# A change to a kernel

A Trainium2 kernel in Tile for eight cores. Each change is traced through the code before it is run; then its result is given, and at the end why.

## The reference

~~~python
import jax, jax.numpy as jnp
from jax import lax
import numpy as np
D_MODEL = 1024
BATCH = 1
SEQ = 256
DEPTH = 2
D_MIX = D_MODEL
CONV_CH = D_MIX // 2
SGU_CH = D_MIX - CONV_CH
CONV_GROUPS = 8
SGU_HEADS = 4
SGU_HEAD_DIM = SGU_CH // SGU_HEADS
CONV_WIDTH = 31
CHUNK = 128
D_IN = 2 * CONV_CH + 2 * SGU_CH
D_FF = 2816
N_EXPERTS = 8
TOP_K = 2
N_DENSE = (DEPTH + 1) // 2
N_MOE = DEPTH // 2
EPS = 1e-6
kernel_name = "hybrid_conv_gmlp_moe_block"
def rms_norm(x, g):
    xf = x.astype(jnp.float32)
    y = xf * lax.rsqrt(jnp.mean(xf * xf, axis=-1, keepdims=True) + EPS)
    return (y * g.astype(jnp.float32)).astype(x.dtype)
def group_layer_norm(x, n_groups, g, b):
    shp = x.shape
    xf = x.astype(jnp.float32).reshape(shp[:-1] + (n_groups, shp[-1] // n_groups))
    mu = jnp.mean(xf, axis=-1, keepdims=True)
    var = jnp.mean(jnp.square(xf - mu), axis=-1, keepdims=True)
    y = ((xf - mu) * lax.rsqrt(var + EPS)).reshape(shp)
    return (y * g.astype(jnp.float32) + b.astype(jnp.float32)).astype(x.dtype)
def causal_depthwise_conv(c, w, b):
    y = lax.conv_general_dilated(
        c, w, window_strides=(1,), padding=[(CONV_WIDTH - 1, 0)],
        dimension_numbers=('NWC', 'WIO', 'NWC'), feature_group_count=c.shape[-1])
    return y + b
def hybrid_mixer(h, w_in, conv_w, conv_b, conv_ng, conv_nb, sgu_ng, sgu_nb, sgu_w, sgu_b, w_out):
    B, S, _ = h.shape
    z = jnp.einsum('bsd,de->bse', h, w_in)
    a, gate, u, v = jnp.split(z, [CONV_CH, 2 * CONV_CH, 2 * CONV_CH + SGU_CH], axis=-1)
    c = a * jax.nn.sigmoid(gate)
    c = causal_depthwise_conv(c, conv_w, conv_b)
    c = jax.nn.silu(group_layer_norm(c, CONV_GROUPS, conv_ng, conv_nb))
    u = jax.nn.gelu(u, approximate=False)
    v = group_layer_norm(jax.nn.gelu(v, approximate=False), SGU_HEADS, sgu_ng, sgu_nb)
    n_chunks = S // CHUNK
    vc = v.reshape(B, n_chunks, CHUNK, SGU_HEADS, SGU_HEAD_DIM)
    mask = jnp.tril(jnp.ones((CHUNK, CHUNK), dtype=bool))
    ws = jnp.where(mask[None], sgu_w, jnp.zeros((), sgu_w.dtype))
    sp = jnp.einsum('hts,bnshd->bnthd', ws, vc) + jnp.transpose(sgu_b)[None, None, :, :, None]
    g_out = u * sp.reshape(B, S, SGU_CH)
    y = jnp.concatenate([c, g_out], axis=-1)
    return jnp.einsum('bse,ed->bsd', y, w_out)
def swiglu(h, wg, wu, wd):
    return jnp.einsum('...f,fd->...d', jax.nn.silu(h @ wg) * (h @ wu), wd)
def moe_swiglu(h, router, wg, wu, wd):
    B, S, D = h.shape
    ht = h.reshape(B * S, D)
    logits = jnp.einsum('td,de->te', ht, router).astype(jnp.float32)
    top_vals, top_idx = lax.top_k(logits, TOP_K)
    gates = jax.nn.softmax(top_vals, axis=-1)
    dense_gate = jnp.sum(jax.nn.one_hot(top_idx, N_EXPERTS, dtype=jnp.float32) * gates[..., None], axis=1)
    dense_gate = dense_gate.astype(h.dtype)
    out = jnp.zeros_like(ht)
    for e in range(N_EXPERTS):
        out = out + dense_gate[:, e:e + 1] * swiglu(ht, wg[e], wu[e], wd[e])
    return out.reshape(B, S, D)
def setup_float32(seed: int = 0) -> dict:
    key = jax.random.key(0)
    ks = jax.random.split(key, 24)
    nrm = lambda k, shp, s: jax.random.normal(k, shp, jnp.float32) * s
    L = DEPTH
    return {
        "x": nrm(ks[0], (BATCH, SEQ, D_MODEL), 1.0),
        "norm_mix": 1.0 + nrm(ks[1], (L, D_MODEL), 0.05),
        "w_in": nrm(ks[2], (L, D_MODEL, D_IN), D_MODEL ** -0.5),
        "conv_w": nrm(ks[3], (L, CONV_WIDTH, 1, CONV_CH), CONV_WIDTH ** -0.5),
        "conv_b": nrm(ks[4], (L, CONV_CH), 0.02),
        "conv_ng": 1.0 + nrm(ks[5], (L, CONV_CH), 0.05),
        "conv_nb": nrm(ks[6], (L, CONV_CH), 0.02),
        "sgu_ng": 1.0 + nrm(ks[7], (L, SGU_CH), 0.05),
        "sgu_nb": nrm(ks[8], (L, SGU_CH), 0.02),
        "sgu_w": nrm(ks[9], (L, SGU_HEADS, CHUNK, CHUNK), CHUNK ** -0.5),
        "sgu_b": 1.0 + nrm(ks[10], (L, SGU_HEADS, CHUNK), 0.1),
        "w_out": nrm(ks[11], (L, D_MIX, D_MODEL), D_MIX ** -0.5),
        "norm_ffn": 1.0 + nrm(ks[12], (L, D_MODEL), 0.05),
        "ffn_wg": nrm(ks[13], (N_DENSE, D_MODEL, D_FF), D_MODEL ** -0.5),
        "ffn_wu": nrm(ks[14], (N_DENSE, D_MODEL, D_FF), D_MODEL ** -0.5),
        "ffn_wd": nrm(ks[15], (N_DENSE, D_FF, D_MODEL), D_FF ** -0.5),
        "moe_router": nrm(ks[16], (N_MOE, D_MODEL, N_EXPERTS), D_MODEL ** -0.5),
        "moe_wg": nrm(ks[17], (N_MOE, N_EXPERTS, D_MODEL, D_FF), D_MODEL ** -0.5),
        "moe_wu": nrm(ks[18], (N_MOE, N_EXPERTS, D_MODEL, D_FF), D_MODEL ** -0.5),
        "moe_wd": nrm(ks[19], (N_MOE, N_EXPERTS, D_FF, D_MODEL), D_FF ** -0.5),
        "norm_final": 1.0 + nrm(ks[20], (D_MODEL,), 0.05),
    }
def reference_float32(x, norm_mix, w_in, conv_w, conv_b, conv_ng, conv_nb, sgu_ng, sgu_nb, sgu_w, sgu_b,
              w_out, norm_ffn, ffn_wg, ffn_wu, ffn_wd, moe_router, moe_wg, moe_wu, moe_wd, norm_final):
    for l in range(DEPTH):
        h = rms_norm(x, norm_mix[l])
        x = x + hybrid_mixer(h, w_in[l], conv_w[l], conv_b[l], conv_ng[l], conv_nb[l],
                             sgu_ng[l], sgu_nb[l], sgu_w[l], sgu_b[l], w_out[l])
        h = rms_norm(x, norm_ffn[l])
        i = l // 2
        if l % 2 == 0:
            x = x + swiglu(h, ffn_wg[i], ffn_wu[i], ffn_wd[i])
        else:
            x = x + moe_swiglu(h, moe_router[i], moe_wg[i], moe_wu[i], moe_wd[i])
    return rms_norm(x, norm_final)
_drawn_inputs = setup_float32
def setup_float32(seed=0):
    import zlib
    import numpy as np
    out = dict(_drawn_inputs(seed))
    spreads = {}
    factors = {'conv_nb': 3.632, 'sgu_nb': 3.929}
    for name, (base, spread) in spreads.items():
        noise = np.random.default_rng([zlib.crc32(name.encode()), seed]).standard_normal(out[name].shape)
        drawn = base * np.exp(spread * noise) if base else spread * noise
        out[name] = __import__('jax').numpy.asarray(drawn.astype(out[name].dtype))
    for name, factor in factors.items():
        out[name] = (out[name] * factor).astype(out[name].dtype)
    return out
def setup_inputs():
    return {k: jnp.asarray(v).astype(jnp.bfloat16) for k, v in setup_float32(0).items()}
def reference(**inputs):
    out = reference_float32(**{k: v.astype(jnp.float32) for k, v in inputs.items()})
    return jax.tree.map(lambda v: v.astype(jnp.bfloat16), out)
~~~

## The kernel

This version passes the check below. Parts that the changes do not touch are left out, as marked.

~~~python
import numpy as np
import concourse.bass as bass
from concourse import mybir
from concourse.masks import make_identity, make_upper_triangular
BF = mybir.dt.bfloat16
F32 = mybir.dt.float32
I32 = mybir.dt.int32
U32 = mybir.dt.uint32
AF = mybir.ActivationFunctionType
OP = mybir.AluOpType
G = [list(range(8))]
EPS = 1e-6
# ... lines 13 to 36 left out
def _body(tc, ins, outs):
    nc = tc.nc
    ET = mybir.EngineType
    sy, ac, ve, pe, gp = nc.sync, nc.scalar, nc.vector, nc.tensor, nc.gpsimd
    with tc.sbuf_pool(name="const", bufs=1) as cp, tc.sbuf_pool(name="wk", bufs=1) as wk, \
            tc.sbuf_pool(name="wt", bufs=1) as wt, tc.psum_pool(name="ps", bufs=4) as pp, tc.psum_pool(name="pg", bufs=1) as gpool:
        def ps(dt=F32):
            n = 512 if dt == F32 else 1024
            return pp.tile([128, n], dt, name="b")
        gbk = [gpool.tile([128, 512], F32, name=f"g{j}") for j in range(4)]
        gps = [gbk[j // 2][:, (j % 2) * 256:(j % 2) * 256 + 256] for j in range(8)]
        xin = wk.tile([128, 2, 1024], BF, name="xin", tag="A")
# ... lines 49 to 51 left out
        vpid = ve.partition_id()
        voff = (vpid % 2) * 64
# ... lines 54 to 56 left out
        def load_win(l, after=None, v=None):
# ... lines 58 to 62 left out
            for lo, col, m in parts if v is None else parts[3:] if v else parts[:3]:
                d = sy.dma_start(out=w[:, :, lo:lo + m], in_=src[:, :, bass.ds(col, m)])
# ... lines 65 to 67 left out
        def load_wou(l, after=None):
            wo = wt.tile([128, 1024], BF, name=f"wou{l}", tag="wou")
            wou.append(wo)
            d = sy.dma_start(out=wo[0:64, :], in_=ins["w_out"][l][bass.ds(pid * 64, 64), :])
            if after is not None:
                gate(d, after)
            sy.dma_start(out=wo[64:128, :], in_=ins["w_out"][l][bass.ds(pid * 64 + 512, 64), :])
# ... lines 75 to 81 left out
        epst = cp.tile([128, 1], F32, name="epst")
        ve.memset(epst[:], EPS)
        cwv = ins["conv_w"][:].rearrange("l j o c -> l j (o c)")
        pn = wk.tile([16, 128], BF, name="pn", tag="mcs")
        ac.dma_start(out=pn[:], in_=ins["norm_mix"][:].rearrange("l (k p) -> (l k) p", p=128))
        ac.activation(dmy[:, 0:1], dmy[:, 1:2], AF.Abs_reciprocal_sqrt)
        ac.dma_start(out=pv[32:63, 0:64], in_=cwv[0])
        ac.dma_start(out=pv[32:47, 64:128], in_=cwv[0, 16:31])
        ac.dma_start(out=pv[16:18, 0:64], in_=ins["conv_b"][:])
# ... lines 91 to 93 left out
        xow = [wk.tile([32, 512], BF, name=f"xow{x}", tag=f"pay{x}") for x in range(2)]
# ... lines 95 to 100 left out
        sy.dma_start(out=snb[:], in_=ins["sgu_nb"][:].rearrange("(o l) d -> o l d", o=1).broadcast_to([128, 2, 64]))
# ... lines 102 to 113 left out
        for x in range(2):
            sy.dma_start(out=xow[x][:], in_=ins["x"][0][bass.ds(pid * 32, 32), x * 512:(x + 1) * 512])
# ... lines 116 to 124 left out
        idn = cp.tile([128, 128], BF, name="idn")
        make_identity(nc, idn[:])
        one = cp.tile([128, 128], BF, name="one")
        gp.memset(one[:], 1.0)
        idf = cp.tile([128, 128], F32, name="idf")
        make_identity(nc, idf[:])
# ... lines 131 to 136 left out
        for h in range(2):
            gp.affine_select(out=cen[64 * h:64 * h + 64, :], in_=cen[64 * h:64 * h + 64, :], compare_op=OP.not_equal,
# ... lines 139 to 141 left out
        om = cp.tile([128, 128], BF, name="om")
        gp.memset(om[:], 1.0 / 1024)
        upi = cp.tile([128, 128], BF, name="upi")
        make_upper_triangular(nc, upi[:], 1.0, diag=True)
        ups = cp.tile([128, 128], BF, name="ups")
        make_upper_triangular(nc, ups[:], 1.0, diag=False)
# ... lines 148 to 151 left out
        cnti = cp.tile([1, 4], I32, name="cnti")
        def table(f):
            ac.activation(dmy[:, 0:1], dmy[:, 1:2], f)
        def warm(n, bank=0):
            for _ in range(n):
                pe.matmul(gps[bank].rearrange("p (a b) -> p a b", a=2), lhsT=idn[:],
                          rhs=idn[:].unsqueeze(1).broadcast_to([128, 2, 128]), start=True, stop=True)
        moe_q = []
        wgs, wus, wds = ins["moe_wg"][0], ins["moe_wu"][0], ins["moe_wd"][0]
        for e in range(2):
            hv = [(0, 704), (704, 1408)]
            order = [(k, h) for k in range(8) for h in hv] if e == 0 else [(k, h) for h in hv for k in range(8)]
            for k, (c0, c1) in order:
                moe_q.append((0.546, mwg[e][:, k, c0:c1], wgs[e][k * 128:(k + 1) * 128, c0:c1]))
                moe_q.append((0.546, mwu[e][:, k, c0:c1], wus[e][k * 128:(k + 1) * 128, c0:c1]))
# ... lines 167 to 169 left out
                    n = min(st, 11 - q)
                    moe_q.append((0.794 * n * (c[1] - c[0]) / 1024, (e, q, c), wds[e][q * 128:(q + n) * 128, c[0]:c[1]].rearrange("(k p) d -> p k d", p=128)))
        def feed(t, after=None):
            first = True
            while moe_q and t >= moe_q[0][0]:
                cost, dst, src = moe_q.pop(0)
                t -= cost
                if isinstance(dst, tuple):
                    e, q, c = dst
                    if e == 1 and q // 3 >= len(mwd[1]):
                        mwd[1].append(wt.tile([128, 3, 1024], BF, name=f"mwd1_{q // 3}", tag=("wg0", "wu0", "wd0", "mwd1_3")[q // 3]))
                    dst = mwd[e][q // 3][:, q % 3:q % 3 + src.shape[1], c[0]:c[1]]
                d = sy.dma_start(out=dst, in_=src)
                if after is not None and first:
                    gate(d, after)
                first = False
        def evac(i, out, in_):
# ... lines 187 to 198 stand in the diff
            tg = {"b": "ag0", "d": "ag1"}[name]
            al = [wk.tile([128, 8, 128], BF, name=f"ag{name}{x}", tag=f"{tg}{x}") for x in "AB"]
            with tc.collective(replica_groups=G, shared_outs=[r[:] for r in al], sems=2, stream=name) as cc:
                inc = []
                for x in range(2):
                    if kmajor:
                        dst = al[x][:].rearrange("p r f -> p (r f)").rearrange("p (k n) -> p k n", k=4)
                        inc.append(cc.remote_dma_broadcast_einops(dst, mine[x][:].rearrange("p (k t) -> p k t", t=32), remote_sem=cc.sems[x], repeat="R p k t -> S p k (R t)"))
                    else:
                        inc.append(cc.remote_dma_broadcast_einops(al[x][:], mine[x][:], remote_sem=cc.sems[x], repeat="R p f -> S p R f"))
# ... lines 209 to 247 stand in the diff
        def evac_bank(j, sv):
            last[0] = evac(j, sv[j // 2][:, 2 * (j % 2):2 * (j % 2) + 2], gbk[j][:].rearrange("p (i s t) -> p i s t", i=2, t=32))
        def mixer(l, hT, hC, R=None, r0=None):
            w = win[l]
            pg, pau = ps(), ps()
            pvs = [ps(), ps()]
            def mm_g(k):
                pe.matmul(pg[0:64, 0:256], lhsT=w[:, k, 128:192], rhs=hT(k), start=(k == 0), stop=(k == 7))
            def mm_au(k):
                pe.matmul(pau[:, 0:256], lhsT=w[:, k, 0:128], rhs=hT(k), start=(k == 0), stop=(k == 7))
            def mm_v(k, n):
                pe.matmul(pvs[n][:, 0:128], lhsT=hC(k, n), rhs=w[:, k, 192:320], start=(k == 0), stop=(k == 7))
            th = wk.tile([64, 256], F32, name=f"th{l}", tag="mA")
            vg = wk.tile([128, 2, 128], F32, name=f"vg{l}", tag="mB")
            if R is not None:
                for k in range(4):
                    mm_g(k)
                pR = R()
# ... lines 266 to 269 left out
                ve.tensor_tensor(out=pgR[:], in0=pg[0:64, 0:256], in1=Rb[0:64, :], op=OP.mult)
                ac.activation(th[:], pgR[:], AF.Tanh, scale=0.5)
# ... lines 272 to 275 left out
                for n in range(2):
                    for k in range(8):
                        mm_v(k, n)
                    ac.activation(vg[:, n, :], pvs[n][:, 0:128], AF.Gelu, scale=r0[:, n:n + 1])
            else:
# ... lines 281 to 286 left out
                ac.activation(th[:], pg[0:64, 0:256], AF.Tanh, scale=0.5)
                for k in range(4, 8):
                    mm_au(k)
                for n in range(2):
                    for k in range(8):
                        mm_v(k, n)
                    ac.activation(vg[:, n, :], pvs[n][:, 0:128], AF.Gelu)
            ug = wk.tile([128, 256], F32, name=f"ug{l}", tag="mC")
            if R is not None:
                th2 = wk.tile([64, 256], F32, name="th2", tag="mD")
                ve.scalar_tensor_tensor(out=th2[:], in0=th[:], scalar=1.0, in1=Rb[0:64, :], op0=OP.add, op1=OP.mult)
                for t0, t1 in ((0, 136), (136, 256)):
                    ve.tensor_tensor(out=cpad[0:64, 30 + t0:30 + t1], in0=th2[:, t0:t1], in1=pau[0:64, t0:t1], op=OP.mult)
                    ve.tensor_tensor(out=cpad[64:128, 14 + t0:14 + t1], in0=th2[:, t0:t1], in1=pau[0:64, t0:t1], op=OP.mult)
                ve.tensor_tensor(out=ug[64:128, :], in0=pau[64:128, 0:256], in1=Rb[64:128, :], op=OP.mult)
                ac.activation(ug[64:128, :], ug[64:128, :], AF.Gelu)
                wst0()
                bc0()
            else:
                for t0, t1 in ((0, 136), (136, 256)):
                    ve.scalar_tensor_tensor(out=cpad[0:64, 30 + t0:30 + t1], in0=th[:, t0:t1], scalar=1.0, in1=pau[0:64, t0:t1], op0=OP.add, op1=OP.mult)
                    ve.scalar_tensor_tensor(out=cpad[64:128, 14 + t0:14 + t1], in0=th[:, t0:t1], scalar=1.0, in1=pau[0:64, t0:t1], op0=OP.add, op1=OP.mult)
                ac.activation(ug[64:128, :], pau[64:128, 0:256], AF.Gelu)
            table(AF.Abs_reciprocal_sqrt)
            pc = ps()
# ... lines 312 to 322 left out
            ac.activation(rv[:], mv[:, :, 1], AF.Abs_reciprocal_sqrt, bias=epst[:])
            sq = wk.tile([64, 256], BF, name=f"csq{l}", tag="mcs")
            ac.activation(sq[:], pc[0:64, 0:256], AF.Square, bias=bc[l][:])
            for n in range(2):
                ve.tensor_scalar(out=vh[:, n, :], in0=vg[:, n, bass.ds(voff, 64)], scalar1=mv[:, n, 0:1], scalar2=rv[:, n:n + 1], op0=OP.subtract, op1=OP.mult)
            if R is not None:
                post_conv()
            psp = ps()
            yT = wk.tile([128, 256], BF, name=f"yT{l}", tag="myT")
            pvv = ps()
            pe.matmul(pvv[0:64, 0:256], lhsT=o64[:], rhs=sq[:], start=True, stop=True)
            for n in range(2):
                pe.matmul(psp[64:128, n * 128:(n + 1) * 128], lhsT=vh[:, n, :], rhs=wsT[l][:], start=True, stop=True)
            warm((12, 13)[l])
            rc = wk.tile([64, 256], F32, name=f"rc{l}", tag="mA")
            ac.activation(rc[:], pvv[0:64, 0:256], AF.Abs_reciprocal_sqrt, bias=epst[0:64, :])
            t2 = wk.tile([128, 2, 128], F32, name=f"t2{l}", tag="mB")
            ve.scalar_tensor_tensor(out=t2[64:128], in0=psp[64:128, 0:256].rearrange("p (n t) -> p n t", n=2),
                                    scalar=par2[64:128, 24 + l:25 + l], in1=Bt[l][64:128, :].unsqueeze(1).broadcast_to([64, 2, 128]),
                                    op0=OP.mult, op1=OP.add)
            ve.tensor_tensor(out=yT[64:128, :], in0=t2[64:128].rearrange("p n t -> p (n t)"), in1=ug[64:128, :], op=OP.mult)
            tt = wk.tile([64, 256], F32, name=f"tt{l}", tag="mD")
            ve.scalar_tensor_tensor(out=tt[:], in0=pc[0:64, 0:256], scalar=bc[l][:], in1=rc[:], op0=OP.add, op1=OP.mult)
            ac.activation(yT[0:64, :], tt[:], AF.Silu, bias=par2[0:64, 26 + l:27 + l], scale=par2[0:64, 24 + l:25 + l])
            send, sv = send_tile(f"m{l}")
            for j in range(4):
                for i in range(2):
                    pe.matmul(bank(j, i), lhsT=wou[l][:, (2 * j + i) * 128:(2 * j + i + 1) * 128], rhs=yT[:], start=True, stop=True)
                evac_bank(j, sv)
            table(AF.Abs_reciprocal_sqrt)
            return send
        warm(4)
        ssq = wk.tile([128, 2], F32, name="ssq")
        junk = wk.tile([128, 2, 1024], BF, name="junk", tag="B")
        for c in range(2):
            ac.activation(junk[:, c, :], xin[:, c, :], AF.Square, accum_out=ssq[:, c:c + 1])
        r0 = wk.tile([128, 2], F32, name="r0")
        ac.activation(r0[:], ssq[:], AF.Abs_reciprocal_sqrt, bias=epst[:], scale=1.0 / 1024)
        table(AF.Gelu)
        par = cp.tile([128, 64], F32, name="par")
        par2 = cp.tile([128, 64], F32, name="par2")
        gffn = [par2[:, 0:8], par2[:, 8:16]]
        gfin = par2[:, 16:24]
        hT0 = wk.tile([128, 8, 256], BF, name="hT0", tag="C")
        parn = cp.tile([128, 16], F32, name="parn")
        gmix = [parn[:, 0:8], parn[:, 8:16]]
        ppn = gps[6].bitcast(BF)
        pe.transpose(ppn[:, 0:16], pn[:], idn[0:16, 0:16])
        ve.tensor_copy(parn[:], ppn[:, 0:16])
        for c in range(2):
            for x in range(2):
                p = ps(BF)
                for k in range(4):
                    pe.transpose(p[:, k * 128:(k + 1) * 128], xin[:, c, (4 * x + k) * 128:(4 * x + k + 1) * 128], idn[:])
                ve.tensor_tensor(out=hT0[:, 4 * x:4 * x + 4, c * 128:(c + 1) * 128], in0=p[:, 0:512].rearrange("p (k t) -> p k t", k=4),
                                 in1=gmix[0][:, 4 * x:4 * x + 4].unsqueeze(2).broadcast_to([128, 4, 128]), op=OP.mult)
        ppv = gps[2].bitcast(BF)
        pe.transpose(ppv[:, 0:64], pv[:], idn[0:64, 0:64])
        dg = wk.tile([128, 2, 128], F32, name="dg", tag="nxg")
        for n in range(2):
            ve.tensor_scalar(out=dg[:, n, :], in0=idn[:], scalar1=r0[:, n:n + 1], scalar2=None, op0=OP.mult)
        ve.tensor_copy(par[:], ppv[:, 0:64])
        warm(4)
# ... lines 386 to 389 left out
        def build_cw(l):
            eng = gp
            eng.tensor_tensor(out=cw[l][:], in0=cen[:].unsqueeze(1).broadcast_to([128, 16, 64]),
                              in1=(par, par2)[l][:, 32:48].unsqueeze(2).broadcast_to([128, 16, 64]), op=OP.mult)
# ... lines 394 to 396 left out
        def consts0(l):
# ... lines 398 to 400 left out
            return lambda: ve.tensor_tensor(out=bc[l][:], in0=par[0:64, 16 + l:17 + l], in1=pb[0:64, 0:1], op=OP.subtract)
        def consts1(l):
            pt = gps[2].bitcast(BF)
            pe.transpose(pt[:, 0:128], sgw[:, l, :], idn[:])
            return lambda: ve.tensor_tensor(out=wsT[l][:], in0=pt[:, 0:128], in1=upi[:], op=OP.mult)
        def consts2(l):
            pB = gps[3]
            pe.matmul(pB[64:128, 0:128], lhsT=snb[:, l, :], rhs=wsT[l][:], start=True, stop=False)
            pe.matmul(pB[64:128, 0:128], lhsT=one[0:1, 0:64], rhs=sgb[0:1, l, :], start=False, stop=True)
# ... lines 410 to 417 left out
        def post_conv():
            consts2(0)
            ppw = gps[6].bitcast(BF)
            pe.transpose(ppw[:, 0:64], pw[:], idn[0:64, 0:64])
            ve.tensor_copy(par2[:], ppw[:, 0:64])
        feed(1.1)
        send = mixer(0, lambda k: hT0[:, k, :], lambda k, n: hT0[:, k, n * 128:(n + 1) * 128], R=bcast_r, r0=r0)
        recv = a2a(send, "a")
        pxo = ps(BF)
        for k in range(8):
            pe.transpose(pxo[:, k * 32:(k + 1) * 32], xow[k // 4][:, (k % 4) * 128:(k % 4) * 128 + 128], idn[0:32, 0:32])
        xT = wk.tile([128, 256], F32, name="xT0", tag="xn0")
        ve.tensor_copy(xT[:], pxo[:, 0:256])
        rtf = cp.tile([128, 8, 8], F32, name="rtf")
        prt = gps[4].bitcast(BF)
        for e in range(8):
            pe.transpose(prt[:, e * 8:(e + 1) * 8], rtr[:, :, e], idn[0:8, 0:8])
        ve.tensor_copy(rtf[:], prt[:, 0:64].rearrange("p (e k) -> p k e", e=8))
        pr = residual(xT)
# ... lines 437 to 443 stand in the diff
        a1 = [t[:].rearrange("p s (k t) -> p k s t", t=32) for t in ag1]
        load_win(1, last[0], True)
        load_wou(1)
        feed(7.7)
        bc1 = consts0(1)
        wst1 = consts1(1)
        bc1()
        wst1()
        warm(8)
        act = wk.tile([128, 3, 256], BF, name="act0", tag="C")
        kk = [128, 128, 96]
        def gu(f, pq, k0, k1):
            m = kk[f]
            for u, wsrc in enumerate((wg0, wu0)):
                for k in range(k0, k1):
                    pe.matmul(pq[u][0:m, 0:256], lhsT=wsrc[:, k, f * 128:f * 128 + m], rhs=a1[k // 4][:, k % 4], start=(k == 0), stop=(k == 7))
        def glu(f, pq):
            m = kk[f]
            sg = wk.tile([128, 256], F32, name=f"sg{f}", tag=f"sgm{f}")
            ac.activation(sg[0:m, :], pq[0][0:m, 0:256], AF.Silu)
            ve.tensor_tensor(out=act[0:m, f, :], in0=sg[0:m, :], in1=pq[1][0:m, 0:256], op=OP.mult)
        pq = [[ps(), ps()], [ps(), ps()], [gbk[2], gbk[3]]]
# ... lines 466 to 473 left out
        send, sv = send_tile("f")
        fl = ps()
# ... lines 476 to 479 left out
            for q in range(2):
                down(j, 0, q)
        for j in range(4):
            for q in range(2 if j < 2 else 0, 3):
                down(j, 0, q)
            if j == 3:
                ac.copy(sv[1][:, 2], bank(3, 0).rearrange("p (s t) -> p s t", t=32))
            for q in range(3):
                down(j, 1, q)
            if j == 3:
                last[0] = ac.copy(sv[1][:, 3], fl[:, 0:256].rearrange("p (s t) -> p s t", t=32))
            if j < 3:
                evac_bank(j, sv)
        table(AF.Abs_reciprocal_sqrt)
        recv = a2a(send, "c")
        feed(2.8, last[0])
# ... lines 496 to 502 stand in the diff
        feed(10.7, last[0])
        consts2(1)
        warm(12)
        a2v = [t[:].rearrange("p r f -> p (r f)").rearrange("p (k n) -> p k n", k=4) for t in a2]
        send = mixer(1, lambda k: a2v[k // 4][:, k % 4], lambda k, n: a2v[k // 4][:, k % 4, n * 128:(n + 1) * 128])
        recv = a2a(send, "e")
# ... lines 509 to 574 stand in the diff
        def load_shapes(i, engines):
            for eng, et in engines:
                _, v = nc.values_load_multi_w_load_instructions(cnt[0:1, i:i + 2], engines=(et,), min_val=1, max_val=256,
                                                                skip_runtime_bounds_check_because="a count of 0/1 flags over 256 tokens, clamped from below when written")
                eng.move_shape([eng.shape_register(i), eng.shape_register(i + 1)], [[(1, v[0])], [(1, v[1])]])
                if i == 2 and eng is pe:
                    eng.move_shape([eng.shape_register(6), eng.shape_register(7)], [[(1, (v[0] + 1) // 2)], [(1, (v[1] + 1) // 2)]])
                    for e in range(2):
                        nE[(eng, "t2", e)] = eng.shape_register(6 + e)
                for e in range(2):
                    nE[(eng, e) if i == 0 else (eng, "b2", e)] = eng.shape_register(i + e)
        def build_p(e):
            for c in range(2):
                ve.tensor_scalar(out=P[:, c, e, :], in0=iot[:], scalar1=po[:, 2 * c + e:2 * c + e + 1], scalar2=mf[:, c, e:e + 1], op0=OP.is_equal, op1=OP.mult)
        build_p(0)
        load_shapes(0, ((pe, ET.PE), (ac, ET.Activation), (ve, ET.DVE)))
        hse = [wk.tile([128, 8, 256], BF, name="hs0", tag="A"), wk.tile([128, 8, 256], BF, name="hs1", tag="B")]
# ... lines 592 to 599 left out
        def dyn_copy(i, e, out, in_):
            if i % 2 == 0:
                ve.tensor_copy(out.shape_from_register(nE[(ve, e)]), in_.shape_from_register(nE[(ve, e)]))
            else:
                ac.activation(out.shape_from_register(nE[(ac, e)]), in_.shape_from_register(nE[(ac, e)]), AF.Copy)
        def gather(e):
            r = nE[(pe, e)]
            for j in range(4):
                p = ps()
                for i in range(2):
                    k = 2 * j + i
                    for c in range(2):
                        pe.matmul(p[:, i * 256:(i + 1) * 256].shape_from_register(r), lhsT=hall[k // 4][:, c, (k % 4) * 128:(k % 4) * 128 + 128],
                                  rhs=P[:, c, e, :].shape_from_register(r), start=(c == 0), stop=(c == 1))
                for i in range(2):
                    dyn_copy(i, e, hse[e][:, 2 * j + i, :], p[:, i * 256:(i + 1) * 256])
        aTs = [wk.tile([128, 11, 256], BF, name=f"aT{e}", tag="C" if e == 0 else "Cx") for e in range(1)]
        def gate_up(e, f, aT):
            r = nE[(pe, e)]
            p = [gps[2 * (f % 4)], gps[2 * (f % 4) + 1]]
            for u, wsrc in enumerate((mwg[e], mwu[e])):
                for k in range(8):
                    pe.matmul(p[u].shape_from_register(r), lhsT=wsrc[:, k, f * 128:(f + 1) * 128],
                              rhs=hse[e][:, k, :].shape_from_register(r), start=(k == 0), stop=(k == 7))
            sg = sgt[f % 3]
            ac.activation(sg[:].shape_from_register(nE[(ac, e)]), p[0].shape_from_register(nE[(ac, e)]), AF.Silu)
# ... lines 626 to 631 stand in the diff
        def build_g():
            for e in range(2):
                p = ps(BF)
                for b in range(2):
                    for c in range(2):
                        pe.transpose(p[:, b * 256 + c * 128:b * 256 + c * 128 + 128], PG[:, c, e, b * 128:(b + 1) * 128], idn[:])
                for b in range(2):
                    evac(b, Gm[:, e, b, :].rearrange("p (q c) -> p c q", c=2), p[:, b * 256:(b + 1) * 256].rearrange("p (c q) -> p c q", c=2))
        def down_j(e, aT, yd, j, split=None):
            r = nE[(pe, e)]
            for i in range(2):
                k = 2 * j + i
                o = split[i] if split else bank(j, i)
                for f in range(11):
                    pe.matmul(o.shape_from_register(r), lhsT=mwd[e][f // 3][:, f % 3, k * 128:(k + 1) * 128],
                              rhs=aT[:, f, :].shape_from_register(r), start=(f == 0), stop=(f == 10))
                if split:
                    evac(i + 1, yd[:, k, :], o)
            if not split:
                evac(j, yd[:, 2 * j:2 * j + 2, :], gbk[j][:].rearrange("p (i t) -> p i t", i=2))
        def slotmajor(e, j, yd):
            for b in range(2):
                p = ps(BF)
                for i in range(2):
                    o, w = p[:, i * 128:(i + 1) * 128], idn[:]
# ... lines 657 to 662 left out
                else:
                    r = nE[(ac, "b2", e)]
                    ac.activation(o.shape_from_register(r), q.shape_from_register(r), AF.Copy)
        def comb(e, b, o, k, first, last):
# ... lines 667 to 670 left out
            pe.matmul(o, lhsT=ys[e][b][:, k * 128:(k + 1) * 128], rhs=q, start=first, stop=last)
        def comb_k(o, k):
            comb(0, 0, o, k, True, False)
            comb(0, 1, o, k, False, False)
            comb(1, 0, o, k, False, False)
            comb(1, 1, o, k, False, True)
# ... lines 677 to 679 left out
        ve.tensor_scalar(out=n2[:], in0=po[0:1, 4:6], scalar1=128.5, scalar2=255.0, op0=OP.is_gt, op1=OP.mult)
        ve.tensor_scalar(out=cnt[0:1, 2:4], in0=n2[:], scalar1=1.0, scalar2=None, op0=OP.add)
        aT = aTs[0]
        for f in range(11):
            gate_up(0, f, aT)
            if f == 1:
                build_pg()
            if f == 6:
                build_g()
        gather(1)
        yd0 = wk.tile([128, 8, 256], BF, name="yd0", tag="A")
        for j in range(4):
            down_j(0, aT, yd0, j)
        load_shapes(2, ((pe, ET.PE), (ac, ET.Activation)))
        aT = wk.tile([128, 11, 256], BF, name="aT1", tag="C")
        for f in range(11):
            gate_up(1, f, aT)
            if 1 <= f <= 4:
# ... lines 698 to 710 stand in the diff
                      rhs=aT[:, f, :].shape_from_register(r1), start=start, stop=(f == 10))
        oA = [gbk[0], gbk[1], gbk[2], gbk[3], pz[0], pz[1]]
        o3 = pz[2:4]
        def down_3(f0, f1):
            for f in range(f0, f1):
                for i in range(2):
                    down_f(f, 6 + i, o3[i][:, 0:256], f == 0)
        def slot_j(j, bk):
            p = bk[:].bitcast(BF)
            for b in range(2):
                for i in range(2):
                    o, w = p[:, b * 256 + i * 128:b * 256 + (i + 1) * 128], idn[:]
                    if b == 1:
                        o, w = (t.shape_from_register(nE[(pe, "t2", 1)]) for t in (o, w))
                    pe.matmul(o, lhsT=yd1[:, 2 * j + i, b * 128:(b + 1) * 128], rhs=w, is_transpose=True, start=True, stop=True)
            ve.tensor_copy(ys[1][0][:, j * 256:(j + 1) * 256], p[:, 0:256])
            r = nE[(ac, "b2", 1)]
            ac.activation(ys[1][1][:, j * 256:(j + 1) * 256].shape_from_register(r), p[:, 256:512].shape_from_register(r), AF.Copy)
        for f in range(11):
            for k in range(6):
                down_f(f, k, oA[k][:, 0:256], f == 0)
        for k in range(6):
            dyn_copy(k, 1, yd1[:, k, :], oA[k][:, 0:256])
        down_3(0, 6)
        slot_j(0, gbk[0])
        slot_j(1, gbk[1])
# ... lines 737 to 763 stand in the diff
                cc.wait_inc(cc.sems[x], inc[x], acquire=[fall[x][:]])
        for x in range(2):
            (sy, ac)[x].dma_start(out=outs[0][0].rearrange("(q c) d -> q c d", c=2)[:, :, x * 512:(x + 1) * 512], in_=fall[x][:])
~~~

## The check

Each version is built for the chip and then run in the instruction-level simulator with its race detector on. The run must end, and the outputs must be finite and agree with the reference within bounds. A version can fail by a data race, a semaphore race, a deadlock, NaN or inf, wrong values, a read of memory that it has not written, or a refusal by the build. The simulator fills memory that was never written with NaN and refuses most reads of bytes that still belong to an earlier tile. Tile gives a tile its slot at its first write; tiles of one tag take their slots in the order in which the code first writes them, while other ready work may be reordered; a deadlock over slots is found when the kernel is built. The race detector takes semaphore waits and drains, with what follows from them, as order. Queue order serves between TensorE's matmuls and transposes, except in the row-tile case below; on another engine it does not order a compute instruction's write after an earlier compute instruction's read, whatever the distance. It also counts as data races, when nothing orders them, two engines on one PSUM bank and 32-partition quadrant, reads included; two matmuls from different row tiles of one tiling mode into one bank and quadrant; and two Pool instructions in which different Q7 cores both read or both write the same 16 partitions, the cores being counted from each operand's start partition. A wait on an engine's compute instruction covers its earlier compute instructions. Most reads of SBUF or PSUM bytes last written under another tensor's name are refused, padding included.

## Change 1, to the kernel above

~~~diff
--- before.py
+++ after.py
@@ -187,12 +187,15 @@
             if i % 2 == 0:
                 return ve.tensor_copy(out, in_)
             return ac.copy(out, in_)
-        def a2a(send, name, K=4):
+        HALF = ((0, 4), (4, 8))
+        THIRD = ((0, 4), (4, 6), (6, 8))
+        def a2a(send, name, cuts=HALF):
             tg = {"a": "recv0", "c": "recv1", "e": "recv0", "z": "recv1"}[name]
-            recv = [wk.tile([128, 8, 32 * m], BF, name=f"recv{name}{x}", tag=f"{tg}{x}") for x, m in (("A", K), ("B", 8 - K))]
-            with tc.collective(replica_groups=G, shared_outs=[r[:] for r in recv], sems=2, stream=name) as cc:
-                inc = [cc.remote_dma_broadcast_einops(recv[x][:], send[x][:], remote_sem=cc.sems[x], rearrange="R p S f -> S p R f") for x in range(2)]
-                for x in range(2):
+            recv = [wk.tile([128, 8, 32 * (k1 - k0)], BF, name=f"recv{name}{x}", tag=f"{tg}{x}") for x, (k0, k1) in zip("ABC", cuts)]
+            n = len(cuts)
+            with tc.collective(replica_groups=G, shared_outs=[r[:] for r in recv], sems=n, stream=name) as cc:
+                inc = [cc.remote_dma_broadcast_einops(recv[x][:], send[x][:], remote_sem=cc.sems[x], rearrange="R p S f -> S p R f") for x in range(n)]
+                for x in range(n):
                     cc.wait_inc(cc.sems[x], inc[x], acquire=[recv[x][:]])
             return recv
         def allgather(mine, name, kmajor=False):
@@ -209,39 +212,51 @@
                 for x in range(2):
                     cc.wait_inc(cc.sems[x], inc[x], acquire=[al[x][:]])
             return al
-        def residual(xold, K=4):
+        def residual(xold):
             p = [ps(), ps()]
-            for x, (k0, k1) in enumerate(((0, K), (K, 8))):
-                pe.matmul(p[x][:, 0:32 * (k1 - k0)], lhsT=idf[:], rhs=xold[:, 32 * k0:32 * k1], start=True, stop=False)
+            for x in range(2):
+                pe.matmul(p[x][:, 0:128], lhsT=idf[:], rhs=xold[:, x * 128:(x + 1) * 128], start=True, stop=False)
             return p
-        def sum_norm(recv, p, g, name, want, K=4):
+        def add_parts(recv, p, g, name, cuts=HALF, dt=F32):
             sq = wk.tile([128, 256], BF, name="sq" + name, tag="nsq")
-            xg = wk.tile([128, 8, 32], F32, name="xg" + name, tag="nxg")
-            pm = ps()
-            for x, (k0, k1) in enumerate(((0, K), (K, 8))):
-                px = p[x][:, 0:32 * (k1 - k0)]
+            xg = wk.tile([128, 8, 32], dt, name="xg" + name, tag="nxg")
+            for (k0, k1), r in zip(cuts, recv):
+                x, c0 = k0 // 4, 32 * (k0 % 4)
                 for s in range(8):
-                    pe.matmul(px, lhsT=idn[:], rhs=recv[x][:, s, :], start=False, stop=(s == 7))
-                ac.activation(sq[:, 32 * k0:32 * k1], px, AF.Square)
-                ve.tensor_tensor(out=xg[:, k0:k1, :], in0=px.rearrange("p (k t) -> p k t", t=32),
-                                 in1=g[:, k0:k1].unsqueeze(2).broadcast_to([128, k1 - k0, 32]), op=OP.mult)
-            for k in range(8):
-                pe.matmul(pm[:, 0:32], lhsT=om[:], rhs=sq[:, k * 32:(k + 1) * 32], start=(k == 0), stop=(k == 7))
-            rs = wk.tile([128, 32], F32, name="rs" + name, tag="nrs")
-            ac.activation(rs[:], pm[:, 0:32], AF.Abs_reciprocal_sqrt, bias=epst[:])
-            h = [wk.tile([128, 128], want, name=f"h{name}{x}", tag=f"nh{x}") for x in range(2)]
-            for x in range(2):
-                last[0] = ve.tensor_tensor(out=h[x][:].rearrange("p (k t) -> p k t", t=32), in0=xg[:, 4 * x:4 * x + 4, :],
-                                           in1=rs[:].unsqueeze(1).broadcast_to([128, 4, 32]), op=OP.mult)
+                    pe.matmul(p[x][:, c0:c0 + 32 * (k1 - k0)], lhsT=idn[:], rhs=r[:, s, :], start=False, stop=(s == 7 and k1 % 4 == 0))
+                if k1 % 4 == 0:
+                    ac.activation(sq[:, x * 128:(x + 1) * 128], p[x][:, 0:128], AF.Square)
+                    ve.tensor_tensor(out=xg[:, 4 * x:4 * x + 4, :], in0=p[x][:, 0:128].rearrange("p (k t) -> p k t", t=32),
+                                     in1=g[:, 4 * x:4 * x + 4].unsqueeze(2).broadcast_to([128, 4, 32]), op=OP.mult)
+            return sq, xg
+        def saver(p, name):
             def save():
                 xn = wk.tile([128, 256], F32, name="x" + name, tag="xn" + str(int(name) % 2))
                 for x in range(2):
                     ve.tensor_copy(xn[:, x * 128:(x + 1) * 128], p[x][:, 0:128])
                 return xn
-            return save, h
+            return save
+        def sum_norm(recv, p, g, name):
+            pm = ps()
+            sq, xg = add_parts(recv, p, g, name)
+            for k in range(8):
+                pe.matmul(pm[:, 0:32], lhsT=om[:], rhs=sq[:, k * 32:(k + 1) * 32], start=(k == 0), stop=(k == 7))
+            rs = wk.tile([128, 32], F32, name="rs" + name, tag="nrs")
+            ac.activation(rs[:], pm[:, 0:32], AF.Abs_reciprocal_sqrt, bias=epst[:])
+            h = [wk.tile([128, 128], BF, name=f"h{name}{x}", tag=f"nh{x}") for x in range(2)]
+            for x in range(2):
+                last[0] = ve.tensor_tensor(out=h[x][:].rearrange("p (k t) -> p k t", t=32), in0=xg[:, 4 * x:4 * x + 4, :],
+                                           in1=rs[:].unsqueeze(1).broadcast_to([128, 4, 32]), op=OP.mult)
+            return saver(p, name), h
+        def rstd_tok(sq, pm, name):
+            for k in range(8):
+                pe.matmul(pm[0:32, 0:1], lhsT=sq[:, k * 32:(k + 1) * 32], rhs=om[:, 0:1], start=(k == 0), stop=(k == 7))
+            rs = wk.tile([32, 1], F32, name="rt" + name, tag="nrs")
+            ac.activation(rs[:], pm[0:32, 0:1], AF.Abs_reciprocal_sqrt, bias=epst[0:32, :])
+            return rs
         last = [None]
-        def send_tile(name, K=4):
-            send = [wk.tile([128, 8, 32 * m], BF, name=f"send{name}{x}", tag=f"send{x}" if m <= 4 else "A") for x, m in enumerate((K, 8 - K))]
+        def send_tile(name, cuts=HALF):
+            send = [wk.tile([128, 8, 32 * (k1 - k0)], BF, name=f"send{name}{x}", tag=f"send{x}") for x, (k0, k1) in enumerate(cuts)]
             return send, [t[:].rearrange("p s (k t) -> p k s t", t=32) for t in send]
         def bank(j, i):
             return gps[2 * j + i]
@@ -437,7 +452,7 @@
         warm(2)
         load_win(1, last[0], False)
         feed(1.1)
-        sv1, h1 = sum_norm(recv, pr, gffn[0], "1", BF)
+        sv1, h1 = sum_norm(recv, pr, gffn[0], "1")
         table(AF.Silu)
         x1 = sv1()
         ag1 = allgather(h1, "b")
@@ -496,7 +511,7 @@
         build_cw(1)
         pr = residual(x1)
         warm(8)
-        sv2, h2 = sum_norm(recv, pr, gmix[1], "2", BF)
+        sv2, h2 = sum_norm(recv, pr, gmix[1], "2")
         table(AF.Gelu)
         x2 = sv2()
         a2 = allgather(h2, "d", True)
@@ -509,66 +524,69 @@
         feed(4.9, last[0])
         pr = residual(x2)
         warm(10)
-        sv3, h3 = sum_norm(recv, pr, gffn[1], "3", F32)
-        table(AF.Silu)
+        pm = ps()
+        sq, xg = add_parts(recv, pr, gffn[1], "3")
+        sv3 = saver(pr, "3")
         h3b = wk.tile([128, 256], BF, name="h3b")
         for x in range(2):
-            ve.tensor_copy(h3b[:, x * 128:(x + 1) * 128], h3[x][:])
-        pl = ps()
+            ve.tensor_copy(h3b[:, x * 128:(x + 1) * 128].rearrange("p (k t) -> p k t", t=32), xg[:, 4 * x:4 * x + 4, :])
+        rs3 = rstd_tok(sq, pm, "3")
+        pl = gbk[1]
         for k in range(8):
-            pe.matmul(pl[0:32, 0:8], lhsT=h3[k // 4][:, (k % 4) * 32:(k % 4) * 32 + 32], rhs=rtf[:, k, :], start=(k == 0), stop=(k == 7))
-        pth = [ps(BF), ps(BF)]
+            pe.matmul(pl[0:32, 0:8], lhsT=xg[:, k, :], rhs=rtf[:, k, :], start=(k == 0), stop=(k == 7))
+        pth = [gbk[2][:].bitcast(BF), gbk[3][:].bitcast(BF)]
         for k in range(8):
             pe.transpose(pth[k // 4][0:32, (k % 4) * 128:(k % 4 + 1) * 128], h3b[:, k * 32:(k + 1) * 32], idn[:])
         pay = [wk.tile([32, 512], BF, name=f"pay{x}", tag=f"pay{x}") for x in range(2)]
+        for x in range(2):
+            ac.activation(pay[x][:], pth[x][0:32, 0:512], AF.Copy, scale=rs3[:])
+        table(AF.Silu)
         lg = wk.tile([32, 8], F32, name="lg")
-        ve.tensor_copy(lg[:], pl[0:32, 0:8])
+        ve.tensor_scalar(out=lg[:], in0=pl[0:32, 0:8], scalar1=rs3[:], scalar2=None, op0=OP.mult)
         m8 = wk.tile([32, 8], F32, name="m8")
         ve.max(m8[:], lg[:])
-        dl = wk.tile([32, 4], F32, name="dl")
-        ve.tensor_tensor(out=dl[:, 0:1], in0=m8[:, 1:2], in1=m8[:, 0:1], op=OP.subtract)
-        ac.copy(pay[0][:], pth[0][0:32, 0:512])
-        ac.activation(dl[:, 1:2], dl[:, 0:1], AF.Tanh, scale=0.5)
-        ac.copy(pay[1][:], pth[1][0:32, 0:512])
         i8 = wk.tile([32, 8], U32, name="i8")
         ve.max_index(i8[:], m8[:], lg[:])
+        dl = wk.tile([32, 1], F32, name="dl")
+        ve.tensor_tensor(out=dl[:], in0=m8[:, 0:1], in1=m8[:, 1:2], op=OP.subtract)
         oh = wk.tile([32, 2, 8], F32, name="oh")
         ve.tensor_tensor(out=oh[:], in0=io8[:].unsqueeze(1).broadcast_to([32, 2, 8]), in1=i8[:, 0:2].unsqueeze(2).broadcast_to([32, 2, 8]), op=OP.is_equal)
-        oa = wk.tile([32, 2, 8], F32, name="oa")
-        ve.tensor_tensor(out=oa[:, 0, :], in0=oh[:, 1, :], in1=oh[:, 0, :], op=OP.subtract)
-        ve.tensor_tensor(out=oa[:, 1, :], in0=oh[:, 1, :], in1=oh[:, 0, :], op=OP.add)
-        gd = wk.tile([32, 8], BF, name="gd")
-        ig = ve.scalar_tensor_tensor(out=gd[:], in0=oa[:, 0, :], scalar=dl[:, 1:2], in1=oa[:, 1, :], op0=OP.mult, op1=OP.add)
+        gd = wk.tile([32, 24], BF, name="gd")
+        oa = wk.tile([32, 8], F32, name="oa")
+        ve.tensor_tensor(out=oa[:], in0=oh[:, 0, :], in1=oh[:, 1, :], op=OP.subtract)
+        ve.tensor_tensor(out=gd[:, 0:8], in0=oh[:, 0, :], in1=oh[:, 1, :], op=OP.add)
+        ig = ve.tensor_scalar(out=gd[:, 8:24].bitcast(F32), in0=oa[:], scalar1=dl[:], scalar2=None, op0=OP.mult)
         x3 = sv3()
         hall = [wk.tile([128, 2, 512], BF, name=f"hall{x}", tag=f"ag1{x}") for x in "AB"]
-        gall = wk.tile([128, 2, 8], BF, name="gall")
+        gall = wk.tile([128, 2, 24], BF, name="gall")
         with tc.collective(replica_groups=G, shared_outs=[hall[0][:], hall[1][:], gall[:]], sems=3, stream="h") as cc:
             pat = dict(repeat="R (p c) f -> S (R p) c f", sizes={"c": 2})
-            inc = [cc.remote_dma_broadcast_einops(hall[0][:], pay[0][:], remote_sem=cc.sems[0], **pat),
-                   cc.remote_dma_broadcast_einops(gall[:], gd[:], remote_sem=cc.sems[1], **pat),
+            inc = [cc.remote_dma_broadcast_einops(gall[:], gd[:], remote_sem=cc.sems[0], **pat),
+                   cc.remote_dma_broadcast_einops(hall[0][:], pay[0][:], remote_sem=cc.sems[1], **pat),
                    cc.remote_dma_broadcast_einops(hall[1][:], pay[1][:], remote_sem=cc.sems[2], **pat)]
-            for x, t in enumerate((hall[0], gall, hall[1])):
+            for x, t in enumerate((gall, hall[0], hall[1])):
                 cc.wait_inc(cc.sems[x], inc[x], acquire=[t[:]])
         feed(100, ig)
-        warm(14)
-        gsl = gall[:, :, bass.ds((vpid // 2) * 2, 2)]
-        mb = wk.tile([128, 2, 2], BF, name="mb")
-        ve.tensor_scalar(out=mb[:], in0=gsl, scalar1=0.0, scalar2=None, op0=OP.is_gt)
+        warm(10)
+        off = (vpid // 2) * 2
+        pk = ps()
+        pkv = pk[:, 0:24].rearrange("p (j e) -> p j e", e=8)
+        m0, m1 = gall[:, 0, 0:8], gall[:, 1, 0:8]
+        pe.matmul(pkv[:, 2], lhsT=one[:], rhs=m0, start=True, stop=False)
+        pe.matmul(pkv[:, 2], lhsT=one[:], rhs=m1, start=False, stop=True)
+        pe.matmul(pkv[:, 0], lhsT=ups[:], rhs=m0, start=True, stop=True)
+        pe.matmul(pkv[:, 1], lhsT=ups[:], rhs=m1, start=True, stop=False)
+        pe.matmul(pkv[:, 1], lhsT=one[:], rhs=m0, start=False, stop=True)
+        warm(5)
         mf = wk.tile([128, 2, 2], F32, name="mf")
-        ve.tensor_scalar(out=mf[:], in0=gsl, scalar1=0.0, scalar2=None, op0=OP.is_gt)
+        ve.tensor_copy(mf[:], gall[:, :, bass.ds(off, 2)])
+        sdl = wk.tile([128, 2, 2], F32, name="sdl")
+        ve.tensor_copy(sdl[:], gall[:, :, 8:24].bitcast(F32)[:, :, bass.ds(off, 2)])
+        cnt = wk.tile([1, 4], I32, name="cnt")
+        ve.tensor_scalar(out=cnt[0:1, 0:2], in0=pkv[0:1, 2, bass.ds(off, 2)], scalar1=64.0, scalar2=None, op0=OP.max)
+        po = wk.tile([128, 6], F32, name="po")
+        ve.tensor_copy(po[:].rearrange("p (j e) -> p j e", e=2), pkv[:, :, bass.ds(off, 2)])
         gt = wk.tile([128, 2, 2], F32, name="gt")
-        ve.tensor_copy(gt[:], gsl)
-        pk = ps()
-        pe.matmul(pk[:, 4:6], lhsT=one[:], rhs=mb[:, 0, :], start=True, stop=False)
-        pe.matmul(pk[:, 4:6], lhsT=one[:], rhs=mb[:, 1, :], start=False, stop=True)
-        pe.matmul(pk[:, 0:2], lhsT=ups[:], rhs=mb[:, 0, :], start=True, stop=True)
-        pe.matmul(pk[:, 2:4], lhsT=ups[:], rhs=mb[:, 1, :], start=True, stop=False)
-        pe.matmul(pk[:, 2:4], lhsT=one[:], rhs=mb[:, 0, :], start=False, stop=True)
-        warm(5)
-        cnt = wk.tile([1, 4], I32, name="cnt")
-        ve.tensor_scalar(out=cnt[0:1, 0:2], in0=pk[0:1, 4:6], scalar1=64.0, scalar2=None, op0=OP.max)
-        po = wk.tile([128, 6], F32, name="po")
-        ve.tensor_copy(po[:], pk[:, 0:6])
         P = wk.tile([128, 2, 2, 256], BF, name="P", tag="send0")
         PG = wk.tile([128, 2, 2, 256], BF, name="PG", tag="send1")
         nE = {}
@@ -626,6 +644,8 @@
             ve.tensor_tensor(out=aT[:, f, :], in0=sg[:], in1=p[1], op=OP.mult)
         Gm = wk.tile([128, 2, 2, 256], BF, name="Gm")
         def build_pg():
+            ac.activation(sdl[:], sdl[:], AF.Tanh, scale=0.5)
+            ve.scalar_tensor_tensor(out=gt[:], in0=sdl[:], scalar=1.0, in1=mf[:], op0=OP.add, op1=OP.mult)
             for e in range(2):
                 for c in range(2):
                     ve.tensor_scalar(out=PG[:, c, e, :], in0=P[:, c, e, :], scalar1=gt[:, c, e:e + 1], scalar2=0.5, op0=OP.mult, op1=OP.mult)
@@ -698,13 +718,16 @@
                 slotmajor(0, f - 1, yd0)
             if f == 5:
                 pz = [ps() for _ in range(4)]
-        send, sv = send_tile("z", 6)
+        send, sv = send_tile("z", THIRD)
         yd1 = wk.tile([128, 8, 256], BF, name="yd1", tag="B")
         gp.memset(yd1[:], 0.0)
         def comb_j(j, eng, bk):
             for i in range(2):
                 comb_k(bk[:, i * 256:(i + 1) * 256], 2 * j + i)
             last[0] = evac(eng, sv[0][:, 2 * j:2 * j + 2], bk[:].rearrange("p (i s t) -> p i s t", i=2, t=32))
+        def comb_1(k, bk):
+            comb_k(bk[:, 0:256], k)
+            last[0] = evac(k, sv[k // 2 - 1][:, k % 2], bk[:, 0:256].rearrange("p (s t) -> p s t", t=32))
         r1 = nE[(pe, 1)]
         def down_f(f, k, o, start):
             pe.matmul(o.shape_from_register(r1), lhsT=mwd[1][f // 3][:, f % 3, k * 128:(k + 1) * 128],
@@ -737,27 +760,32 @@
         slot_j(2, gbk[2])
         down_3(6, 9)
         comb_j(0, 0, pz[0])
-        comb_j(1, 1, pz[1])
         down_3(9, 11)
         for i in range(2):
-            dyn_copy(i + 1, 1, yd1[:, 6 + i, :], o3[i][:, 0:256])
-        comb_j(2, 1, gbk[0])
+            dyn_copy(1, 1, yd1[:, 6 + i, :], o3[i][:, 0:256])
+        comb_j(1, 1, pz[1])
         slot_j(3, gbk[3])
-        for i in range(2):
-            comb_k(gbk[1 + i][:, 0:256], 6 + i)
-            evac(i, sv[1][:, i], gbk[1 + i][:, 0:256].rearrange("p (s t) -> p s t", t=32))
+        comb_1(4, gbk[0])
+        comb_1(5, gbk[1])
+        comb_1(6, gbk[2])
+        comb_1(7, pz[0])
         table(AF.Abs_reciprocal_sqrt)
-        recv = a2a(send, "z", 6)
-        pr = residual(x3, 6)
+        recv = a2a(send, "z", THIRD)
+        pr = residual(x3)
         warm(3)
-        x4, h4 = sum_norm(recv, pr, gfin, "4", BF, 6)
+        pm = ps()
+        sq, xg = add_parts(recv, pr, gfin, "4", THIRD, BF)
+        rs4 = rstd_tok(sq, pm, "4")
         fin = [wk.tile([32, 512], BF, name=f"fin{x}", tag=f"pay{x}") for x in range(2)]
         fall = [wk.tile([128, 2, 512], BF, name=f"fall{x}", tag=f"ag0{x}") for x in "AB"]
         for x in range(2):
-            pth = ps(BF)
+            pth = gbk[2 + x][:].bitcast(BF)
             for k in range(4):
-                pe.transpose(pth[0:32, k * 128:(k + 1) * 128], h4[x][:, k * 32:(k + 1) * 32], idn[:])
-            evac(x, fin[x][:], pth[0:32, 0:512])
+                pe.transpose(pth[0:32, k * 128:(k + 1) * 128], xg[:, 4 * x + k, :], idn[:])
+            if x == 0:
+                ac.activation(fin[x][:], pth[0:32, 0:512], AF.Copy, scale=rs4[:])
+            else:
+                ve.tensor_scalar(out=fin[x][:], in0=pth[0:32, 0:512], scalar1=rs4[:], scalar2=None, op0=OP.mult)
         with tc.collective(replica_groups=G, shared_outs=[t[:] for t in fall], sems=2, stream="y") as cc:
             inc = [cc.remote_dma_broadcast_einops(fall[x][:], fin[x][:], remote_sem=cc.sems[x], repeat="R (p c) f -> S (R p) c f", sizes={"c": 2}) for x in range(2)]
             for x in range(2):
~~~

### Trace

1. Hunks in order.
 - `a2a(send, name, cuts)`: two or three receive tiles, tags `recv0A/B` or `recv1A/B/C`; n semaphores, n sends, n waits.
 - `residual`: always two PSUM tiles of 128 columns.
 - `add_parts`, `saver`, `sum_norm`, `rstd_tok`: the norm is split up; tags `nsq`, `nxg`, `nrs`.
 - `send_tile`: tags `send0..2`, no longer `A`.
 - Router part: `xg` unnormalised; `pl` in `gbk[1]`, `pth` in `gbk[2]`, `gbk[3]`; `gd` and `gall` grow to 24 columns with fp32 bytes in 8:24; the broadcast order changes; `pk` holds 24 columns; new `sdl`.
 - `build_pg`: tanh and `gt` move here.
 - Tail: `send_tile("z", THIRD)`, `comb_1`, new bank use, three-way a2a, final scaling by `rs4`.

2. Receive shapes. THIRD gives widths 128, 64, 64, and `zip("ABC", cuts)` names three tiles. With n=3, `sems=n`, `range(n)` sends and `range(n)` waits all agree. `send_tile` makes the same widths. HALF gives 128 and 128 for the other streams, as K=4 did. Indices match.

3. Could the tag `send0` deadlock? `P` ([128,2,2,256] bf16, 2048 bytes) holds it, and the first z tile is 8·128·2 = 2048 bytes. `P` is read by `gather(0)`, `build_pg` and `gather(1)`, all coded before the first z write in `comb_j(0, 0, pz[0])`, and none depends on z. `PG` in `send1` is read last in `build_g` at f=6 of expert 0. Both release; `send2` is fresh.

4. Space: `send2` and `recv1C` add 1024 bytes each; `recv1A` shrinks by 1024, and the two `nh` tiles by 256 each as F32 goes. `gall`, `gd` and `sdl` add about a hundred. Net growth is well below 1 KiB; the total cannot be formed from the printed lines.

5. Partial accumulation with THIRD. `residual` writes `p[1][:, 0:128]` with start, setting the bits for all 128 columns. Cut (4,6): x=1, c0=0, columns 0:64, eight adds with start=False. Cut (6,8): x=1, c0=64, columns 64:128, eight adds, and stop at s=7 since 8%4=0. Does columns 0:64 never having stop matter? The Trainium skill's PSUM page states that `last_mm` has no observable effect on hardware, cut (6,8) ends with stop in the same bank, and no second start enters that bank before `ac.activation(sq...)`. For cut (0,4), k1%4=0 gives the square and product at once; for (4,6), 6%4=2 skips them; (6,8) does them. All of `sq` and `xg` is written before reading.

6. `rstd_tok`: `lhsT=sq[:, k*32...]` is [128,32], `rhs=om[:, 0:1]`, output `pm[0:32, 0:1]`: the mean square per token on a partition. `rs` is [32,1], bias `epst[0:32]`. Token partitions match `pth[x][0:32]` and `pl[0:32]`, so it serves as a per-partition scale. Since the gain is in `xg` and rstd is constant per token, transposing first and scaling after gives the same value up to rounding.

7. PSUM slots. Router: `pr` two, `pm` one, `pk` one: four of four. `pr` ends with `sv3()`, `pm` with `rs3`, neither needing a later tile. Tail: `pz` takes four; `pz[0]` and `pz[1]` end with the combs, `pz[2]` and `pz[3]` with the copies of `o3`. Then `residual` takes two and `pm` one. No cycle appears.

8. Bank conflicts in `gbk`: `warm` writes `gbk[0]` only, while `pl` and `pth` lie in 1 to 3. Each is one tile, so earlier mixer evacuations of those banks are ordered by its access history. Each `pl` product accumulates alone in `gbk[1]`; the transposes accumulate nothing. Only [0:32] and columns 0:512 are read, all written by four transposes of 128 columns.

9. Payload bytes. `gd[:, 0:8]` is oh0+oh1; `gd[:, 8:24].bitcast(F32)` is [32,8] at byte 16 of a 48-byte row. In `gall` the row is 96 bytes, c steps 48, so the fp32 view has step 12 and start 4: aligned. All 24 columns are written before sending. Low halves of fp32 words seen as bf16 may have NaN patterns: would that spoil something? The send does not change dtype, no arithmetic reads 8:24 as bf16, and `sdl` reads them as fp32. Whether the simulator tests a copy for NaN is not shown.

10. Semaphores of "h": inc lists gall, hall[0], hall[1]; the waits enumerate `(gall, hall[0], hall[1])`, the same order and indices. The acquires cover every tile read later.

11. `pk`: column group 2 finishes both adds before group 0's start clears the bank's bits; group 0 is single; group 1 starts and adds once before any further start. Values remain. `pkv[:, :, ds(off,2)]` is [128,3,2], and `po` viewed with e=2 matches. Columns 0:2 and 2:4 are positions, 4:6 counts, as `2*c+e` and `po[0:1, 4:6]` expect. For core 7 off=6, so 6:8 lies within 8.

12. Gates: dl=m0−m1, oa=±1, so sdl=±d; gt=(tanh(sdl/2)+1)·mf is twice the softmax gate, and `build_pg` multiplies by 0.5. Unselected tokens have mf=0. `gt` is written in `build_pg` before its only printed reads. The in-place tanh is a single instruction after the `sdl` copy. The old bf16 test is replaced by an exact 0/1 `mf`.

13. Tail combs: k=0..3 fill `sv[0][:, 0:4]`; `comb_1` k=4,5 give `sv[1][:, 0]`, `[:, 1]`; k=6,7 give `sv[2][:, 0]`, `[:, 1]`. Each is [128,8,32] on both sides. Were the ys blocks made first? slot_j(0), (1), (2) precede the first combs; `slot_j(3, gbk[3])` follows both copies of `yd1[:, 6:8]` and precedes k=6. `dyn_copy(1, 1, ...)` uses `nE[(ac, 1)]`, set by `load_shapes(0, ...)`. Reuse of `gbk[0..2]` and `pz[0]` follows reads that the tile history orders.

14. Final: `xg` bf16 blocks [128,32] transpose with bf16 `idn` into a bf16 view of `gbk[2+x]`, then scale by `rs4` [32,1] from SBUF. PSUM input with an SBUF scalar is legal on both engines. `fin` is fully written and tag `pay{x}` is free after "h".

15. No fault is established. The riskiest new access is the fp32 payload inside the bf16 `gall`; the read `gall[:, :, 8:24].bitcast(F32)` matches the write in `gd` byte for byte. Next is the split accumulation, closed by the single start over 0:128. The forecast is a pass, with residual doubt over NaN patterns in transit and the bitcast of a strided slice.

Verdict before the run: it passes the check (chance of passing: 77 in 100).

### Result

The version produced NaN or inf.

~~~text
concourse.bass_interp.WorkerFailure: Worker process crashed during simulation: 3 (exit code 1), 7 (exit code 1)
Worker 3 raised bass_rust.NonfiniteError: gd_999 has 2 nan elements, 0.26041666666666663%
(The other workers' errors are in this exception's `raised`, and on stderr.)
~~~

## Trying a fix

Worker 3's message says that `gd_999` has 2 NaN elements, 0.2604 per cent. Two of 768 is that share, and 32·24 = 768, so the whole tile was tested as bf16, as `remote_dma_broadcast_einops(gall[:], gd[:], ...)` reads it. The change packs fp32 deltas through `gd[:, 8:24].bitcast(F32)`. A finite fp32 word may have a low half with all eight bf16 exponent bits set and a nonzero mantissa: a bf16 NaN. A token's two chosen experts hold +d and -d with the same low half, which likely makes the pair. Step 9 raised this doubt and dismissed it. The repair must give the payload a dtype in which every word is finite. Both `gd` and `gall` get it here. Declaring both F32 keeps one send and the exact deltas.

~~~diff
--- before.py
+++ after.py
@@ -552,12 +552,12 @@
         oh = wk.tile([32, 2, 8], F32, name="oh")
         ve.tensor_tensor(out=oh[:], in0=io8[:].unsqueeze(1).broadcast_to([32, 2, 8]), in1=i8[:, 0:2].unsqueeze(2).broadcast_to([32, 2, 8]), op=OP.is_equal)
-        gd = wk.tile([32, 24], BF, name="gd")
+        gd = wk.tile([32, 12], F32, name="gd")
         oa = wk.tile([32, 8], F32, name="oa")
         ve.tensor_tensor(out=oa[:], in0=oh[:, 0, :], in1=oh[:, 1, :], op=OP.subtract)
-        ve.tensor_tensor(out=gd[:, 0:8], in0=oh[:, 0, :], in1=oh[:, 1, :], op=OP.add)
-        ig = ve.tensor_scalar(out=gd[:, 8:24].bitcast(F32), in0=oa[:], scalar1=dl[:], scalar2=None, op0=OP.mult)
+        ve.tensor_tensor(out=gd[:, 0:4].bitcast(BF), in0=oh[:, 0, :], in1=oh[:, 1, :], op=OP.add)
+        ig = ve.tensor_scalar(out=gd[:, 4:12], in0=oa[:], scalar1=dl[:], scalar2=None, op0=OP.mult)
         x3 = sv3()
         hall = [wk.tile([128, 2, 512], BF, name=f"hall{x}", tag=f"ag1{x}") for x in "AB"]
-        gall = wk.tile([128, 2, 24], BF, name="gall")
+        gall = wk.tile([128, 2, 12], F32, name="gall")
         with tc.collective(replica_groups=G, shared_outs=[hall[0][:], hall[1][:], gall[:]], sems=3, stream="h") as cc:
             pat = dict(repeat="R (p c) f -> S (R p) c f", sizes={"c": 2})
@@ -572,5 +572,5 @@
         pk = ps()
         pkv = pk[:, 0:24].rearrange("p (j e) -> p j e", e=8)
-        m0, m1 = gall[:, 0, 0:8], gall[:, 1, 0:8]
+        m0, m1 = gall[:, 0, 0:4].bitcast(BF), gall[:, 1, 0:4].bitcast(BF)
         pe.matmul(pkv[:, 2], lhsT=one[:], rhs=m0, start=True, stop=False)
         pe.matmul(pkv[:, 2], lhsT=one[:], rhs=m1, start=False, stop=True)
@@ -580,7 +580,7 @@
         warm(5)
         mf = wk.tile([128, 2, 2], F32, name="mf")
-        ve.tensor_copy(mf[:], gall[:, :, bass.ds(off, 2)])
+        ve.tensor_copy(mf[:], gall[:, :, 0:4].bitcast(BF)[:, :, bass.ds(off, 2)])
         sdl = wk.tile([128, 2, 2], F32, name="sdl")
-        ve.tensor_copy(sdl[:], gall[:, :, 8:24].bitcast(F32)[:, :, bass.ds(off, 2)])
+        ve.tensor_copy(sdl[:], gall[:, :, 4:12][:, :, bass.ds(off, 2)])
         cnt = wk.tile([1, 4], I32, name="cnt")
         ve.tensor_scalar(out=cnt[0:1, 0:2], in0=pkv[0:1, 2, bass.ds(off, 2)], scalar1=64.0, scalar2=None, op0=OP.max)
~~~

The deltas are now finite fp32 elements. The mask pairs, made of 0 and 1.0 in bf16, form finite fp32 words such as 0x3f803f80 or a subnormal, and their bf16 views are finite too. Rows stay 48 bytes, so space, semaphore counts and the broadcast shape hold. New risks are the bf16 view of a four-word slice with a register-held offset, and a fault in the rewritten tail that the stop at `gd_999` hid. A pass is more likely. Chance of passing: 80 in 100.

The patched version passed the check.

The pass confirms that naming the payload F32 quiets the check; the 48 bytes of each row and the values are as before, and it was not run on a chip. Nothing is given up. Retyping `gall` was not tested alone. Step 9 was not simply "dismissed": it wrote "is not shown". Nor must the whole payload be finite under one dtype: a separate F32 tile for the deltas would also do.

## Why change 1 failed

The check judges the bits of the source of a `repeat=` send like this one as elements of the dtype that the send names, whoever wrote them and under whatever view. The rule comes from the message and the pass. Before the change `gd` held only gates written as bf16, so its elements were finite numbers.

On a chip only the checker objects: the send names no cast, and the printed reads take columns 8:24 back as float32.

The trace in hindsight. Step 9 reached the place and left it open. It set the NaN patterns aside because "no arithmetic reads 8:24 as bf16", a true statement, and added "Whether the simulator tests a copy for NaN is not shown". The forecast of a pass thereby counted on a transfer's source not being examined, though the check as stated lists NaN or inf among the ways a version fails.

The chance could have been estimated beforehand. There are 256 tokens, each with one low half, and 254 of 65536 patterns, about 1 in 258, are NaN as bf16. So about one bad token is expected over the eight cores if low halves are even; at least one is more likely than not. Workers 3 and 7 crashed; only worker 3's tile is printed, and worker 7's cause is likely the same.

Step 15 named the payload as riskiest and kept a "residual doubt over NaN patterns in transit", but forecast a pass on byte-for-byte agreement, which says nothing about values under the bf16 name. The patched version keeps those bytes and passes under the F32 name. The runs show no second fault.

To carry over. When a change packs float32 data into a bf16 tile by `bitcast` and sends the whole tile under bf16, work out which low halves read as NaN or inf and how many values are drawn, since the simulator checks the source under the dtype that the send names.
